# Regrouping of the per-chunk key/key and key/query score matmuls in `prepare`, with the PSUM layout and the multiplies that consume it

A Trainium2 kernel in Tile, reviewed for correctness before it was run.

## The reference

~~~python
import jax, jax.numpy as jnp
from jax import lax
import numpy as np
D_MODEL = 1024
BATCH = 1
SEQ = 128
DEPTH = 1
DEC_BATCH = 1
DEC_SEQ = 512
PAST_LEN = 128
GRID_W = 64
H_A = 8
DK = 64
DV = 64
W_A = H_A * DV
W_B = 512
CONV_W = 3
CHUNK = 64
D_FF = ((8 * D_MODEL // 3 + 255) // 256) * 256
N_IN = 3 * H_A * DK + W_A + 2 * H_A + 2 * H_A + 3 * W_B + 2 * D_MODEL
SPLITS = tuple(np.cumsum([3 * H_A * DK, W_A, 2 * H_A, 2 * H_A, 3 * W_B]).tolist())
EPS = 1e-6
kernel_name = "hybrid_deltanet_shortconv_diffusion_step"
def rms_norm(x, g):
    xf = x.astype(jnp.float32)
    y = xf * lax.rsqrt(jnp.mean(xf * xf, axis=-1, keepdims=True) + EPS)
    return (y * g.astype(jnp.float32)).astype(x.dtype)
def l2norm(t):
    return t * lax.rsqrt(jnp.sum(t * t, axis=-1, keepdims=True) + EPS)
def conv_centred(x, w, n_rows):
    b, t, ch = x.shape
    xr = x.reshape(b * n_rows, t // n_rows, ch)
    y = lax.conv_general_dilated(xr, w[:, None, :].astype(x.dtype), window_strides=(1,),
                                 padding=((CONV_W // 2, CONV_W // 2),),
                                 dimension_numbers=('NWC', 'WIO', 'NWC'),
                                 feature_group_count=ch)
    return y.reshape(b, t, ch)
def gated_delta_chunked(q, k, v, beta, g, s0):
    b, h, t, _ = q.shape
    n = t // CHUNK
    rs = lambda a: a.reshape(b, h, n, CHUNK, *a.shape[3:])
    q, k, v, beta, g = rs(q), rs(k), rs(v), rs(beta), rs(g)
    g = jnp.cumsum(g, axis=-1)
    tri_incl = jnp.tril(jnp.ones((CHUNK, CHUNK), bool))
    tri_strict = jnp.tril(jnp.ones((CHUNK, CHUNK), bool), -1)
    diff = g[..., :, None] - g[..., None, :]
    decay = jnp.where(tri_incl, jnp.exp(jnp.where(tri_incl, diff, 0.0)), 0.0)
    kb = k * beta[..., None]
    lower = jnp.where(tri_strict, jnp.einsum('bhncd,bhned->bhnce', kb, k) * decay, 0.0)
    eye = jnp.eye(CHUNK, dtype=jnp.float32)
    tmat = lax.linalg.triangular_solve(eye + lower, jnp.broadcast_to(eye, lower.shape),
                                       left_side=True, lower=True)
    u = jnp.einsum('bhnce,bhned->bhncd', tmat, v * beta[..., None])
    w = jnp.einsum('bhnce,bhned->bhncd', tmat, kb * jnp.exp(g)[..., None])
    attn = jnp.where(tri_incl, jnp.einsum('bhncd,bhned->bhnce', q, k) * decay, 0.0)
    g_last = g[..., -1]
    k_tail = k * jnp.exp(g_last[..., None] - g)[..., None]
    q_head = q * jnp.exp(g)[..., None]
    def step(s, xs):
        q_c, w_c, u_c, a_c, k_c, gl = xs
        v_new = u_c - jnp.einsum('bhcd,bhde->bhce', w_c, s)
        o = jnp.einsum('bhcd,bhde->bhce', q_c, s) + jnp.einsum('bhce,bhed->bhcd', a_c, v_new)
        s = s * jnp.exp(gl)[..., None, None] + jnp.einsum('bhcd,bhce->bhde', k_c, v_new)
        return s, o
    mv = lambda a: jnp.moveaxis(a, 2, 0)
    s_fin, o = lax.scan(step, s0, (mv(q_head), mv(w), mv(u), mv(attn), mv(k_tail), mv(g_last)))
    o = jnp.moveaxis(o, 0, 2).reshape(b, h, t, -1)
    return o, s_fin
def mixing(h, s0, n_rows, w_in, conv_qkv, a_log, dt_bias, onorm, conv_sc, w_br_a, w_br_b, w_out):
    b, t, _ = h.shape
    p = h @ w_in
    qkv, z, beta, a, sc, gates = jnp.split(p, SPLITS, axis=-1)
    qkv = jax.nn.silu(conv_centred(qkv, conv_qkv, n_rows))
    q, k, v = jnp.split(qkv, 3, axis=-1)
    heads = lambda x, d: x.reshape(b, t, H_A, d).transpose(0, 2, 1, 3).astype(jnp.float32)
    q = l2norm(heads(q, DK)) * (DK ** -0.5)
    k = l2norm(heads(k, DK))
    v = heads(v, DV)
    dirs = lambda x: x.astype(jnp.float32).reshape(b, t, 2, H_A).transpose(2, 0, 3, 1)
    beta = jax.nn.sigmoid(dirs(beta))
    g = -jnp.exp(a_log.astype(jnp.float32))[:, None, :, None] * jax.nn.softplus(
        dirs(a) + dt_bias.astype(jnp.float32)[:, None, :, None])
    s0 = s0.astype(jnp.float32)
    o_f, s_f = gated_delta_chunked(q, k, v, beta[0], g[0], s0[:, 0])
    fl = lambda x: jnp.flip(x, axis=2)
    o_b, s_b = gated_delta_chunked(fl(q), fl(k), fl(v), fl(beta[1]), fl(g[1]), s0[:, 1])
    o = (o_f + fl(o_b)).transpose(0, 2, 1, 3)
    o = o * lax.rsqrt(jnp.mean(o * o, axis=-1, keepdims=True) + EPS) * onorm.astype(jnp.float32)
    o = (o * jax.nn.silu(z.astype(jnp.float32).reshape(b, t, H_A, DV))).reshape(b, t, W_A)
    y_a = o.astype(h.dtype) @ w_br_a
    bg, cg, xs = jnp.split(sc, 3, axis=-1)
    y_b = (bg * conv_centred(cg * xs, conv_sc, n_rows)) @ w_br_b
    ga, gb = jnp.split(gates, 2, axis=-1)
    m = jax.nn.sigmoid(ga) * y_a + jax.nn.sigmoid(gb) * y_b
    return m @ w_out, jnp.stack([s_f, s_b], axis=1)
def layer(x, mod, s0, n_rows, norm_gains, w_in, conv_qkv, a_log, dt_bias, onorm, conv_sc,
          w_br_a, w_br_b, w_out, w_ffn_in, w_ffn_out):
    sh1, sc1, gt1, sh2, sc2, gt2 = jnp.split(mod[:, None, :], 6, axis=-1)
    h = rms_norm(x, norm_gains[0]) * (1 + sc1) + sh1
    y, s_fin = mixing(h, s0, n_rows, w_in, conv_qkv, a_log, dt_bias, onorm, conv_sc,
                      w_br_a, w_br_b, w_out)
    x = x + gt1 * rms_norm(y, norm_gains[1])
    h = rms_norm(x, norm_gains[2]) * (1 + sc2) + sh2
    gate, up = jnp.split(h @ w_ffn_in, 2, axis=-1)
    y = (jax.nn.silu(gate) * up) @ w_ffn_out
    x = x + gt2 * rms_norm(y, norm_gains[3])
    return x, s_fin
def setup_inputs(seed: int = 0) -> dict:
    key = jax.random.key(seed)
    ks = jax.random.split(key, 20)
    nrm = lambda k, shape, s: jax.random.normal(k, shape, jnp.float32) * s
    dt = jnp.exp(jax.random.uniform(ks[10], (DEPTH, 2, H_A), jnp.float32,
                                    np.log(1e-3), np.log(1e-1)))
    return {
        "x_prompt": nrm(ks[0], (BATCH, SEQ, D_MODEL), 1.0),
        "x_sample": nrm(ks[1], (DEC_BATCH, DEC_SEQ, D_MODEL), 1.0),
        "state_delta": nrm(ks[2], (DEC_BATCH, DEPTH, 2, H_A, DK, DV), 0.05),
        "c": nrm(ks[3], (DEC_BATCH, D_MODEL), 1.0),
        "c_ctx": nrm(ks[4], (D_MODEL,), 1.0),
        "w_mod": nrm(ks[5], (DEPTH, D_MODEL, 6 * D_MODEL), 0.5 * D_MODEL ** -0.5),
        "b_mod": nrm(ks[6], (DEPTH, 6 * D_MODEL), 0.02),
        "norm_gains": 1.0 + nrm(ks[7], (DEPTH, 4, D_MODEL), 0.02),
        "w_in": nrm(ks[8], (DEPTH, D_MODEL, N_IN), D_MODEL ** -0.5),
        "conv_qkv": nrm(ks[9], (DEPTH, CONV_W, 3 * H_A * DK), CONV_W ** -0.5),
        "a_log": jnp.log(jax.random.uniform(ks[11], (DEPTH, 2, H_A), jnp.float32, 1.0, 16.0)),
        "dt_bias": dt + jnp.log(-jnp.expm1(-dt)),
        "onorm": 1.0 + nrm(ks[12], (DEPTH, DV), 0.02),
        "conv_sc": nrm(ks[13], (DEPTH, CONV_W, W_B), CONV_W ** -0.5),
        "w_branch_a": nrm(ks[14], (DEPTH, W_A, D_MODEL), W_A ** -0.5),
        "w_branch_b": nrm(ks[15], (DEPTH, W_B, D_MODEL), W_B ** -0.5),
        "w_out": nrm(ks[16], (DEPTH, D_MODEL, D_MODEL), D_MODEL ** -0.5),
        "w_ffn_in": nrm(ks[17], (DEPTH, D_MODEL, 2 * D_FF), D_MODEL ** -0.5),
        "w_ffn_out": nrm(ks[18], (DEPTH, D_FF, D_MODEL), D_FF ** -0.5),
    }
def reference(x_prompt, x_sample, state_delta, c, c_ctx, w_mod, b_mod, norm_gains, w_in,
              conv_qkv, a_log, dt_bias, onorm, conv_sc, w_branch_a, w_branch_b, w_out,
              w_ffn_in, w_ffn_out):
    rows = x_sample.shape[1] // GRID_W
    y_p = x_prompt
    s_zero = jnp.zeros((x_prompt.shape[0], 2, H_A, DK, DV), jnp.float32)
    new_states = []
    for l in range(DEPTH):
        mod_ctx = (jax.nn.silu(c_ctx) @ w_mod[l] + b_mod[l])[None, :]
        y_p, s_fin = layer(y_p, mod_ctx, s_zero, 1, norm_gains[l], w_in[l], conv_qkv[l],
                           a_log[l], dt_bias[l], onorm[l], conv_sc[l], w_branch_a[l],
                           w_branch_b[l], w_out[l], w_ffn_in[l], w_ffn_out[l])
        new_states.append(s_fin)
    new_state_delta = jnp.stack(new_states, axis=1).astype(x_prompt.dtype)
    y_s = x_sample
    for l in range(DEPTH):
        mod_lat = jax.nn.silu(c) @ w_mod[l] + b_mod[l]
        y_s, _ = layer(y_s, mod_lat, state_delta[:, l], rows, norm_gains[l], w_in[l],
                       conv_qkv[l], a_log[l], dt_bias[l], onorm[l], conv_sc[l],
                       w_branch_a[l], w_branch_b[l], w_out[l], w_ffn_in[l], w_ffn_out[l])
    return (y_p, y_s, new_state_delta)
_drawn_inputs = setup_inputs
def setup_inputs(seed=0):
    import zlib
    import numpy as np
    out = dict(_drawn_inputs(seed))
    spreads = {}
    factors = {'state_delta': 8.0, 'onorm': 8.0}
    for name, (base, spread) in spreads.items():
        noise = np.random.default_rng([zlib.crc32(name.encode()), seed]).standard_normal(out[name].shape)
        drawn = base * np.exp(spread * noise) if base else spread * noise
        out[name] = __import__('jax').numpy.asarray(drawn.astype(out[name].dtype))
    for name, factor in factors.items():
        out[name] = (out[name] * factor).astype(out[name].dtype)
    return out
~~~

## The kernel before

This version passed the check below.

Parts that the change does not touch are left out, as marked.

~~~python
import itertools
from contextlib import ExitStack, nullcontext
import numpy as np
import concourse.bass as bass
import concourse.tile as tile
from concourse import mybir
F32 = mybir.dt.float32
F32R = mybir.dt.float32r
I32 = mybir.dt.int32
AF = mybir.ActivationFunctionType
ALU = mybir.AluOpType
AX = mybir.AxisListType
PSUM = bass.MemoryType.PSUM
DRAM = bass.MemoryType.DRAM
P = 128
D = 1024
KT = D // P
CTX = 128
LAT = 512
TOK = CTX + LAT
NT = TOK // P
HALF = TOK // 2
H = 8
DK = 64
NPAIR = 4
W = 512
DFF = 2816
FT = DFF // P
EPS = 1e-6
NEG = -1.0e30
NIN_T = 45
class Kernel:
# ... lines 33 to 38 left out
    def split(self, raw, shape, tag, pool=None, bufs=None, urgent=True, low=None, high=None):
# ... lines 40 to 42 left out
        hi = pool.tile(shape, F32R, name=tag + "h", tag=tag + "h", **kw)
        lo = pool.tile(shape, F32R, name=tag + "l", tag=tag + "l", **kw)
# ... lines 45 to 50 left out
    def load_w(self, src, shape, pool=None, urgent=True):
        raw = self.rpool.tile(shape, F32, name="wr", tag="wr", bufs=self.nraw)
        self.nc.sync.dma_start(out=raw, in_=src)
        return self.split(raw, shape, "w", pool, urgent=urgent)
    def rsqrt(self, out, x, pool, n, tag):
        nc = self.nc
        xh = pool.tile([P, n], F32, name=tag + "xh", tag=tag + "xh")
        t = pool.tile([P, n], F32, name=tag + "t", tag=tag + "t")
# ... lines 59 to 66 left out
    def mm3(self, out, ah, al, bh, bl, start, stop):
        mm = self.nc.tensor.matmul
        mm(out, lhsT=ah, rhs=bh, start=start, stop=False)
        mm(out, lhsT=ah, rhs=bl, start=False, stop=False)
        mm(out, lhsT=al, rhs=bh, start=False, stop=stop)
    def gemm_cm(self, w, xT, half, kt=KT):
        sl = half if isinstance(half, slice) else slice(half * HALF, (half + 1) * HALF)
        ps = self.psd.tile([P, 512], F32, name="d", tag="d")[:, 0:sl.stop - sl.start]
# ... lines 75 to 78 left out
    def constants(self):
        nc = self.nc
        c = self.cst
        ones = c.tile([P, P], F32, name="ones")
        nc.gpsimd.memset(ones, 1.0)
        self.ones = ones
        self.onesr = c.tile([P, P], F32R, name="onesr")
        nc.vector.tensor_copy(out=self.onesr, in_=ones)
        ident = c.tile([P, P], F32, name="ident")
# ... lines 88 to 90 left out
        tri = c.tile([P, 4, P], F32, name="tri")
# ... lines 92 to 98 left out
        self.epst = c.tile([P, 1], F32, name="epst")
        nc.gpsimd.memset(self.epst, EPS)
        selb = c.tile([5, 2, P], F32, name="selb")
        nc.sync.dma_start(out=selb, in_=self.I["sel"])
        self.selb = selb
        taps = c.tile([P, 3, 12], F32, name="taps")
        nc.sync.dma_start(out=taps, in_=self.I["conv_qkv"])
        self.taps = taps
        tapsc = c.tile([P, 3, 4], F32, name="tapsc")
        nc.sync.dma_start(out=tapsc, in_=self.I["conv_sc"])
        self.tapsc = tapsc
        gains = c.tile([P, 4, KT], F32, name="gains")
        nc.sync.dma_start(out=gains, in_=self.I["gains_cm"])
        self.gains = gains
        on = c.tile([P, 1], F32, name="onorm")
        nc.sync.dma_start(out=on, in_=self.I["onorm"])
        self.onorm = on
    def cond(self):
        nc = self.nc
        cv = self.cst.tile([P, KT, 2], F32, name="cv")
        nc.sync.dma_start(out=cv, in_=self.I["c2"])
        th = self.cst.tile([P, KT, 2], F32, name="cth")
# ... lines 121 to 123 left out
        cs = self.cst.tile([P, KT, 4], F32R, name="cs")
# ... lines 125 to 127 left out
        cz = self.cst.tile([P, KT, 4], F32, name="cz")
# ... lines 129 to 131 left out
    def mod_job(self, blk, alloc, finish, load=None):
# ... lines 133 to 142 left out
        for h in range(2):
            row = self.cst.tile([5, 512], F32, name="mrow", tag="mrow", bufs=2)
# ... lines 145 to 148 left out
    def cm_finish(self, out, alloc=None):
        nc = self.nc
        def f(h, row):
            ps = alloc() if alloc else self.psd.tile([P, 512], F32, name="d", tag="d")
            for k in range(4):
                nc.tensor.matmul(ps[:, 2 * k:2 * k + 2], lhsT=row[:, k * P:(k + 1) * P], rhs=self.selb[:, :, 0],
                                 start=True, stop=True)
            nc.scalar.copy(out=out[:, 4 * h:4 * h + 4, :], in_=ps[:, 0:8].rearrange("p (k v) -> p k v", v=2))
        return f
# ... lines 158 to 173 left out
    def sum_rows(self, out, acc, s, m):
        mm = self.nc.tensor.matmul
        if isinstance(acc, tuple):
            mm(out, lhsT=self.onesr[:, 0:m], rhs=acc[0][:, s], start=True, stop=False)
            mm(out, lhsT=self.onesr[:, 0:m], rhs=acc[1][:, s], start=False, stop=True)
        else:
            mm(out, lhsT=self.ones[:, 0:m], rhs=acc[:, s], start=True, stop=True)
    def gate_rows(self, out, gain, g, alloc, parts=None):
        nc = self.nc
# ... lines 183 to 192 left out
    def cm_rows(self, out, pool, alloc, parts=None):
        nc = self.nc
        def f(v, acc):
            row = pool.tile([1, D], F32, name="crow", tag="crow", bufs=1)
            scr = self.dram.tile([D], F32, name="cscr", tag="cscr", bufs=4)
# ... lines 198 to 213 left out
    def rstd(self, xs, pool, tag, eps=EPS, scale=1.0 / D):
        nc = self.nc
        acc = pool.tile([P, len(xs)], F32, name=tag + "acc", tag=tag + "acc", bufs=2)
        for i, x in enumerate(xs):
            junk = pool.tile([P, x.shape[-1]], F32, name="njunk", tag="njunk", bufs=1)
# ... lines 219 to 222 left out
    def rstd_of(self, ss, pool, tag, eps=EPS, scale=1.0 / D):
        nc = self.nc
        v, xh, t, r = (pool.tile([P, 1], F32, name=tag + n, tag=tag + n, bufs=2) for n in ("v", "xh", "t", "r"))
# ... lines 226 to 233 left out
    def gates(self, hT, w):
        nc = self.nc
        c = self.gat
        rows = self.da.tile([P, TOK], F32, name="barows", tag="t25")
# ... lines 238 to 240 left out
        pw = self.psw.tile([P, 1024], F32, name="w", tag="w")
        for t in range(NT):
            nc.tensor.transpose(pw[:, t * P:(t + 1) * P], rows[:, t * P:(t + 1) * P], self.ident)
        par = c.tile([P, 2, 16], F32, name="par")
        nc.sync.dma_start(out=par[:, 0, :], in_=self.I["dt_bias"].broadcast_to([P, 16]))
        nc.sync.dma_start(out=par[:, 1, :], in_=self.I["a_log"].broadcast_to([P, 16]))
        nc.scalar.activation(out=par[:, 1, :], in_=par[:, 1, :], func=AF.Exp)
        gtmp = self.da.tile([P, 4, NT, 32], F32, name="gtmp", tag="t25")
        x, u, w1, l = (gtmp[:, i] for i in range(4))
        pv = pw[:, 0:TOK].rearrange("p (t x) -> p t x", x=P)
        nc.vector.tensor_tensor(out=x[:, :, 0:16], in0=par[:, 0, :].unsqueeze(1).broadcast_to([P, NT, 16]),
                                in1=pv[:, :, 0:16], op=ALU.add)
        nc.vector.tensor_scalar(out=x[:, :, 16:32], in0=pv[:, :, 16:32], scalar1=-1.0, scalar2=None, op0=ALU.mult)
        nc.vector.scalar_tensor_tensor(out=u, in0=x, scalar=-1.0, in1=x, op0=ALU.mult, op1=ALU.max)
        nc.scalar.activation(out=u, in_=u, func=AF.Exp, scale=-1.0)
# ... lines 256 to 261 left out
        g = c.tile([P, 2, NT, H], F32, name="g")
        lnb = c.tile([P, 2, NT, H], F32, name="lnb")
        for d in range(2):
            nc.vector.scalar_tensor_tensor(out=g[:, d], in0=x[:, :, d * 8:d * 8 + 8], scalar=-1.0,
                                           in1=par[:, 1, d * 8:d * 8 + 8].unsqueeze(1).broadcast_to([P, NT, H]),
                                           op0=ALU.mult, op1=ALU.mult)
            nc.vector.tensor_scalar(out=lnb[:, d], in0=x[:, :, 16 + d * 8:24 + d * 8], scalar1=-1.0,
                                    scalar2=None, op0=ALU.mult)
        n = NT * H
        pg = self.psw.tile([P, 1024], F32, name="w", tag="w")
        for d in range(2):
            gd = g[:, d].rearrange("p t h -> p (t h)")
            nc.tensor.matmul(pg[:, d * n:(d + 1) * n], lhsT=self.tri[:, d, :], rhs=gd, start=True, stop=True)
            nc.tensor.matmul(pg[:, 512 + d * n:512 + (d + 1) * n], lhsT=self.tri[:, 2 + d, :], rhs=gd,
                             start=True, stop=True)
        G = c.tile([P, 2, NT, H], F32, name="G")
        fl = lambda a: a.rearrange("p d t h -> p (d t h)")
        nc.vector.tensor_copy(out=fl(G), in_=pg[:, 0:2 * n])
        GB = c.tile([P, 2, NT, H], F32, name="GB")
        nc.vector.tensor_tensor(out=fl(GB), in0=fl(G), in1=fl(lnb), op=ALU.add)
        eGB = c.tile([P, 2, NT, H], F32, name="eGB")
        nc.scalar.activation(out=eGB, in_=GB, func=AF.Exp)
        eT = c.tile([P, 2, NT, H], F32, name="eT")
        nc.scalar.activation(out=fl(eT), in_=pg[:, 512:512 + 2 * n], func=AF.Exp)
        beta = c.tile([P, 2, NT, H], F32, name="beta")
        nc.scalar.activation(out=beta, in_=lnb, func=AF.Exp)
        pl = self.psw.tile([P, 1024], F32, name="w", tag="w")
        for c2 in range(2):
            hs, os = slice(c2 * 64, c2 * 64 + 64), slice(64 - c2 * 64, 128 - c2 * 64)
            for d in range(2):
                nc.tensor.matmul(pl[os, d * 512:d * 512 + n], lhsT=self.ones[hs, 0:64],
                                 rhs=g[hs, d].rearrange("p t h -> p (t h)"), start=True, stop=True)
        egl = c.tile([P, 2, NT, H], F32, name="egl")
        for d in range(2):
            nc.scalar.activation(out=egl[:, d].rearrange("p t h -> p (t h)"), in_=pl[:, d * 512:d * 512 + n],
                                 func=AF.Exp)
        pr = self.psw.tile([P, 1024], F32, name="w", tag="w")
        rsb = self.da.tile([P, TOK], F32, name="rsb", tag="t25")
        for t in range(NT):
            s = slice(t * P, (t + 1) * P)
            nc.tensor.matmul(pr[0:8, s], lhsT=g[:, 0, t, :], rhs=self.tri[:, 0, :], start=True, stop=True)
            nc.tensor.matmul(pr[32:40, s], lhsT=g[:, 1, t, :], rhs=self.tri[:, 1, :], start=True, stop=True)
            nc.tensor.matmul(pr[64:72, s], lhsT=g[:, 1, t, :], rhs=self.tri[:, 1, :], start=True, stop=False)
            nc.tensor.matmul(pr[64:72, s], lhsT=lnb[:, 1, t, :], rhs=self.ident, start=False, stop=True)
        scr = self.dram.tile([3, 2, H, NT, 64], F32, name="scr")
        for i in range(3):
# ... lines 308 to 312 left out
        scre = self.dram.tile([2, H, TOK], F32, name="scre")
# ... lines 314 to 334 left out
    def qkv(self, p, hT):
        nc = self.nc
        out = []
        for j in (1, 0, 2):
            w = self.load_w(self.I["w_in"][1 + 3 * p + j], [P, KT, P])
            i = 4 * j + p
            y = self.da.tile([P, TOK], F32, name="cm", tag="cm", bufs=4)
# ... lines 342 to 350 left out
    def prepare(self, p, qkv):
        nc, dn, dc, g = self.nc, self.da, self.dc, self.g
        mm = nc.tensor.matmul
        h2 = slice(2 * p, 2 * p + 2)
        bc = lambda a, n: a.unsqueeze(len(a.shape)).broadcast_to(list(a.shape) + [n])
        T5 = lambda a: a.rearrange("p (t h x) -> p t h x", t=NT, h=2)
        tok = {}
        for j in (1, 0, 2):
            pw = self.psw.tile([P, 1024], F32, name="w", tag="w")
            for t in range(NT):
                nc.tensor.transpose(pw[:, t * P:(t + 1) * P], qkv[j][:, t * P:(t + 1) * P], self.ident)
            x = dn.tile([P, TOK], F32, name="tk", tag="t25")
            (nc.scalar.copy, nc.scalar.copy, nc.scalar.copy)[j](out=x, in_=pw[:, 0:TOK])
            tok[j] = x
        q, k, v = (tok[j] for j in range(3))
        ss = dn.tile([P, 2, NT * 2], F32, name="ss")
        for j in range(2):
            sq = dn.tile([P, TOK], F32, name="sq", tag="t25")
# ... lines 369 to 372 left out
        rn = dn.tile([P, 2, NT * 2], F32, name="rn")
# ... lines 374 to 377 left out
        fac = dn.tile([P, 2, 2, NT, 2], F32, name="fac")
# ... lines 379 to 381 left out
        qh = dn.tile([P, TOK], F32, name="qh", tag="t25")
        kh = dn.tile([P, TOK], F32, name="kh", tag="t25")
        nc.vector.tensor_tensor(out=T5(kh), in0=T5(k), in1=bc(rk, 64), op=ALU.mult)
        nc.gpsimd.tensor_tensor(out=T5(qh), in0=T5(q), in1=bc(rq, 64), op=ALU.mult)
        half = lambda c2: slice(c2 * 64, c2 * 64 + 64)
        KU = dc.tile([P, 2, 2, NT, 2, 64], F32, name="KU")
        RS = dc.tile([P, 2, 2, NT, 2, 64], F32, name="RS")
        AQ = dc.tile([P, 2, 2, 2, NT, 64], F32, name="AQ")
        for c2 in range(2):
            s = half(1 - c2)
            for d in range(2):
                nc.gpsimd.tensor_tensor(out=KU[s, d, c2], in1=bc(g["egl"][s, d, :, h2], 64),
                                        in0=self.ident[s, s].unsqueeze(1).unsqueeze(1).broadcast_to([64, NT, 2, 64]),
                                        op=ALU.mult)
        kt = dc.tile([P, 2, NT, 2, 64], F32, name="kt")
        kl = dn.tile([P, 2, NT, 2, 64], F32, name="kl")
        bv = dn.tile([P, 2, NT, 2, 64], F32, name="bv")
        for d in range(2):
            nc.vector.tensor_tensor(out=kt[:, d], in0=T5(k), in1=bc(fac[:, 0, d], 64), op=ALU.mult)
            nc.gpsimd.tensor_tensor(out=kl[:, d], in0=T5(k), in1=bc(fac[:, 1, d], 64), op=ALU.mult)
            nc.vector.tensor_tensor(out=bv[:, d], in0=T5(v), in1=bc(g["beta"][:, d, :, h2], 64), op=ALU.mult)
        fl = lambda a: a.rearrange("p d t h x -> p d (t h x)")
        for c2 in range(2):
            nc.gpsimd.dma_start(out=fl(KU[half(c2), :, c2]), in_=fl(kl[half(c2)]))
            nc.gpsimd.dma_start(out=fl(RS[half(c2), :, c2]), in_=fl(bv[half(c2)]))
        kqT = dn.tile([P, 2, TOK], F32, name="kqT", tag="kb")
        for j, x in enumerate((kh, qh)):
            pw = self.psw.tile([P, 1024], F32, name="w", tag="w")
            for t in range(NT):
                nc.tensor.transpose(pw[:, t * P:(t + 1) * P], x[:, t * P:(t + 1) * P], self.ident)
            nc.scalar.copy(out=kqT[:, j, :], in_=pw[:, 0:TOK])
        qtT = dn.tile([P, 2, TOK], F32, name="qtT")
        for hd in range(2):
            nc.sync.dma_start(out=qtT[half(hd)], in_=g["scre"][:, 2 * p + hd].unsqueeze(0).broadcast_to([64, 2, TOK]))
        for d in range(2):
            nc.vector.tensor_tensor(out=qtT[:, d], in0=kqT[:, 1], in1=qtT[:, d], op=ALU.mult)
        qv = qtT.rearrange("p d (t c x) -> p d t c x", c=2, x=64)
        for hd in range(2):
            for c2 in range(2):
                for d in range(2):
                    nc.gpsimd.dma_start(out=AQ[half(1 - c2), d, c2, hd], in_=qv[half(hd), d, :, c2])
        em = dn.tile([P, 2, 2, NT, 64], F32, name="em")
        ea = dn.tile([P, 2, 2, NT, 64], F32, name="ea")
        for c2 in range(2):
            for t_, d, i in ((em, 0, 0), (em, 1, 2), (ea, 0, 0), (ea, 1, 1)):
                nc.sync.dma_start(out=t_[c2 * 64:c2 * 64 + 64, d].rearrange("p h t x -> p (h t x)"),
                                  in_=g["scr"][i, c2, h2].rearrange("h t x -> (h t x)").unsqueeze(0).broadcast_to([64, TOK]))
        pc = lambda a, d: bc(g[a][:, d, :, h2].rearrange("p t h -> p h t"), 64)
        sub = lambda e, o, a, b: e.tensor_tensor(out=o, in0=a, in1=b, op=ALU.subtract)
        sub(nc.vector, em[:, 0], pc("GB", 0), em[:, 0])
        sub(nc.vector, em[:, 1], em[:, 1], pc("G", 1))
        sub(nc.gpsimd, ea[:, 0], ea[:, 0], pc("G", 0))
        sub(nc.vector, ea[:, 1], ea[:, 1], pc("G", 1))
        fm = lambda a: a.rearrange("p h t x -> p (h t) x")
        for c2 in range(2):
            s = slice(c2 * 64, c2 * 64 + 64)
            o = em[s].rearrange("p d h t x -> p (d h t) x")
            nc.gpsimd.affine_select(out=o, in_=o, pattern=[[0, 20], [-1, 64]], compare_op=ALU.is_gt, fill=NEG,
                                    base=0, channel_multiplier=1)
            o = fm(ea[s, 0])
            nc.gpsimd.affine_select(out=o, in_=o, pattern=[[0, 10], [1, 64]], compare_op=ALU.is_ge, fill=NEG,
                                    base=0, channel_multiplier=-1)
            o = fm(ea[s, 1])
            nc.gpsimd.affine_select(out=o, in_=o, pattern=[[0, 10], [-1, 64]], compare_op=ALU.is_ge, fill=NEG,
                                    base=0, channel_multiplier=1)
        nc.scalar.activation(out=em, in_=em, func=AF.Exp)
        nc.scalar.activation(out=ea, in_=ea, func=AF.Exp)
        kq3 = kqT.rearrange("p j (n x) -> p j n x", x=64)
        for hd in range(2):
            hs = slice(hd * 64, hd * 64 + 64)
            pw = self.psw.tile([P, 1024], F32, name="w", tag="w")
            for t in range(NT):
                for c2 in range(2):
                    n = 2 * t + c2
                    mm(pw[c2 * 64:c2 * 64 + 64, t * P:(t + 1) * P], lhsT=kq3[hs, 0, n, :], rhs=kq3[hs, :, n, :],
                       start=True, stop=True)
            pv = pw[:, 0:TOK].rearrange("p (t j x) -> p j t x", j=2, x=64)
            for d in range(2):
                nc.vector.tensor_tensor(out=em[:, d, hd], in0=em[:, d, hd], in1=pv[:, 0], op=ALU.mult)
            for d in range(2):
                nc.vector.tensor_tensor(out=ea[:, d, hd], in0=ea[:, d, hd], in1=pv[:, 1], op=ALU.mult)
        for c2 in range(2):
            nc.gpsimd.dma_start(out=AQ[half(c2), :, c2].rearrange("p d h t x -> p d (h t x)"),
                              in_=ea[half(c2)].rearrange("p d h t x -> p d (h t x)"))
        Md, EW = self.Md, self.EW
        emv = em.rearrange("p d h t x -> p (d h t) x")
        Ev = [EW[:, :, c2].rearrange("p d h t x -> p d (h t) x") for c2 in range(2)]
        quad = [(c2, b, slice(c2 * 64 + b * 32, c2 * 64 + b * 32 + 32)) for c2 in range(2) for b in range(2)]
        for c2, b, s in quad:
            cp = (nc.vector.tensor_copy, nc.scalar.copy)[b]
            cp(out=Md[s, 0:20], in_=emv[s, :, b * 32:b * 32 + 32])
        B = dn.tile([P, 32, 32], F32, name="blk", tag="kb")
        X = dn.tile([P, 32, 32], F32, name="X")
        tmp = dn.tile([P, 256], F32, name="otmp")
        nc.vector.transpose(out=B.rearrange("q r x -> q x r"), in_=Md.rearrange("p m x -> p x m"))
        nc.vector.tensor_scalar(out=X, in0=B, scalar1=-1.0, scalar2=None, op0=ALU.mult)
        nc.vector.memset(X.rearrange("q r x -> q (r x)")[:, 0:32 * 32:33], 1.0)
        for j in range(1, 31):
            n = 31 - j
            t = tmp[:, 0:n * j].rearrange("q (a b) -> q a b", b=j)
            nc.vector.tensor_tensor(out=t, in0=B[:, j + 1:32, j:j + 1].broadcast_to([P, n, j]),
                                    in1=X[:, j:j + 1, 0:j].broadcast_to([P, n, j]), op=ALU.mult)
            nc.vector.tensor_tensor(out=X[:, j + 1:32, 0:j], in0=X[:, j + 1:32, 0:j], in1=t, op=ALU.subtract)
        RT = dn.tile([P, 32, 32], F32, name="RT", tag="kb")
        R = dn.tile([P, 32, 32], F32, name="R")
        nc.vector.transpose(out=RT.rearrange("p m x -> p x m"), in_=X)
        nc.vector.transpose(out=R.rearrange("p m x -> p x m"), in_=X.rearrange("q r x -> q x r"))
        for c2, b, s in quad:
            nc.scalar.copy(out=Ev[c2][s, 0, :, b * 32:b * 32 + 32], in_=RT[s, 0:10])
            nc.scalar.copy(out=Ev[c2][s, 1, :, b * 32:b * 32 + 32], in_=R[s, 10:20])
        pw = self.psv.tile([P, 1024], F32, name="v", tag="v")
        Y = dn.tile([P, 20, 32], F32, name="Y")
        for m in range(20):
            for c2 in range(2):
                s0 = slice(c2 * 64, c2 * 64 + 32)
                s1 = slice(c2 * 64 + 32, c2 * 64 + 64)
                mm(pw[s0, m * 32:m * 32 + 32], lhsT=emv[s1, m, 0:32], rhs=RT[s1, m, :], start=True, stop=True,
                   tile_position=(c2 * 64 + 32, c2 * 64))
        for c2 in range(2):
            s0 = slice(c2 * 64, c2 * 64 + 32)
            cp = (nc.scalar.copy, nc.scalar.copy)[c2]
            cp(out=Y[s0].rearrange("p m x -> p (m x)"), in_=pw[s0, 0:TOK])
        pw = self.psv.tile([P, 1024], F32, name="v", tag="v")
        quads = [(c2, slice(c2 * 64, c2 * 64 + 32), slice(c2 * 64 + 32, c2 * 64 + 64)) for c2 in range(2)]
        for m in range(10):
            for c2, s0, s1 in quads:
                o = slice(m * 32, m * 32 + 32)
                mm(pw[s0, o], lhsT=R[s0, m], rhs=Y[s0, m], start=True, stop=True, tile_position=(c2 * 64, c2 * 64))
                mm(pw[s1, o], lhsT=Y[s0, 10 + m], rhs=R[s0, 10 + m], start=True, stop=True,
                   tile_position=(c2 * 64, c2 * 64 + 32))
        for c2, s0, s1 in quads:
            nc.scalar.activation(out=Ev[c2][s0, 0, :, 32:64], in_=pw[s0, 0:320].rearrange("p (m x) -> p m x", x=32),
                                 func=AF.Copy, scale=-1.0)
            nc.vector.tensor_scalar(out=Ev[c2][s1, 1, :, 0:32], in0=pw[s1, 0:320].rearrange("p (m x) -> p m x", x=32),
                                    scalar1=-1.0, scalar2=None, op0=ALU.mult)
        return dict(kt=kt, KU=KU, R=RS, AQ=AQ)
    def scan(self, p, pre):
        nc, dn, EW = self.nc, self.dc, self.EW
        kt, KU, R, AQ = (pre[n] for n in ("kt", "KU", "R", "AQ"))
        mm = nc.tensor.matmul
        h2 = slice(2 * p, 2 * p + 2)
        half = lambda c2: slice(c2 * 64, c2 * 64 + 64)
        bc = lambda a, n: a.unsqueeze(len(a.shape)).broadcast_to(list(a.shape) + [n])
        for d in range(2):
            pw = self.psv.tile([P, 1024], F32, name="v", tag="v")
            for hd in range(2):
                for t in range(NT):
                    for c2 in range(2):
                        s, o = half(c2), half(1 - c2)
                        i = (hd * NT + t) * 64
                        mm(pw[o, i:i + 64], lhsT=kt[s, d, t, hd, :], rhs=EW[s, d, c2, hd, t, :], start=True, stop=True)
            for c2 in range(2):
                o = half(1 - c2)
                dst = EW[o, d, c2].rearrange("p h t x -> p (h t x)")
                if d:
                    nc.vector.tensor_scalar(out=dst, in0=pw[o, 0:TOK], scalar1=-1.0, scalar2=None, op0=ALU.mult)
                else:
                    nc.scalar.activation(out=dst, in_=pw[o, 0:TOK], func=AF.Copy, scale=-1.0)
        st = self.I["state"]
        for d in range(2):
# ... lines 542 to 544 left out
        SF = dn.tile([P, 2, 64], F32, name="SF")
        cp = (nc.scalar.copy, nc.vector.tensor_copy)
        for s_ in range(8):
            ps = self.pss.tile([P, 512], F32, name="s", tag="s")
            par = (s_ % 2, 1 - s_ % 2)
            lat = (1 + s_ // 2, 4 - s_ // 2)
            ts = lambda d: ([0] if s_ < 2 else []) + [lat[d]]
            sel = lambda d: slice(0, lat[d] + 1, lat[d]) if s_ < 2 else slice(lat[d], lat[d] + 1)
            n = len(ts(0))
            def both(off, w):
                for x in range(n):
                    for hd in range(2):
                        for d in range(2):
                            o, t, c2 = off + x * 128 + hd * 64, ts(d)[x], par[d]
                            mm(ps[half(c2), o:o + 64], lhsT=w(d, c2, t, hd), rhs=R[:, d, c2, t, hd, :], start=True, stop=True)
            both(0, lambda d, c2, t, hd: EW[:, d, c2, hd, t, :])
            for d in range(2):
                c2 = par[d]
                cp[d](out=R[half(c2), d, c2, sel(d)].rearrange("p t h x -> p t (h x)"),
                      in_=ps[half(c2), 0:n * 128].rearrange("p (t x) -> p t x", x=128))
            if s_ == 7:
                continue
            both(256, lambda d, c2, t, hd: KU[:, d, c2, t, hd, :])
            for d in range(2):
                c2 = par[d]
                nxt = R[half(c2), d, 1 - c2]
                pn = ps[half(c2), 256:256 + n * 128].rearrange("p (t x) -> p t x", x=128)
# ... lines 572 to 580 left out
        po = self.psv.tile([P, 1024], F32, name="v", tag="v")
        for t in (2, 3, 1, 4, 0):
            for hd in range(2):
                i = (t * 2 + hd) * 64
                for d in range(2):
                    for c2 in range(2):
                        mm(po[half(c2), i:i + 64], lhsT=AQ[:, d, c2, hd, t, :], rhs=R[:, d, c2, t, hd, :],
                           start=(d == 0), stop=(d == 1))
        sq = dn.tile([P, TOK], F32, name="sq", tag="o25")
        nc.scalar.activation(out=sq, in_=po[:, 0:TOK], func=AF.Square)
        so = dn.tile([P, NT * 2], F32, name="so")
        nc.vector.tensor_reduce(out=so, in_=sq.rearrange("p (a x) -> p a x", x=64), axis=AX.X, op=ALU.add)
        nc.vector.tensor_scalar(out=so, in0=so, scalar1=1.0 / 64, scalar2=EPS, op0=ALU.mult, op1=ALU.add)
        ro = dn.tile([P, NT * 2], F32, name="ro")
        self.rsqrt(ro, so, dn, NT * 2, "on")
        ob = dn.tile([P, TOK], F32, name="ob", tag="o25")
        nc.vector.tensor_tensor(out=ob.rearrange("p (a x) -> p a x", x=64), in0=bc(ro, 64),
                                in1=po[:, 0:TOK].rearrange("p (a x) -> p a x", x=64), op=ALU.mult)
        pw = self.psv.tile([P, 1024], F32, name="v", tag="v")
        for t in range(NT):
            nc.tensor.transpose(pw[:, t * P:(t + 1) * P], ob[:, t * P:(t + 1) * P], self.ident)
        nc.vector.scalar_tensor_tensor(out=self.zf[:, p, :], in0=pw[:, 0:TOK], scalar=self.onorm, in1=self.zf[:, p, :],
                                       op0=ALU.mult, op1=ALU.mult)
    def zgate(self, p, hT):
# ... lines 605 to 611 left out
    def short(self, i, hT):
# ... lines 613 to 615 left out
        cx = ab.tile([P, TOK], F32, name="cx", tag="dt", bufs=2)
        y = ab.tile([P, TOK], F32, name="cy", tag="dt", bufs=2)
# ... lines 618 to 627 left out
        nc.vector.tensor_scalar(out=y, in0=cx, scalar1=self.tapsc[:, 1, i:i + 1], scalar2=None, op0=ALU.mult)
        self.conv(cx, self.tapsc, i, y, 0, 10, True)
        wb = self.load_w(self.I["w_in"][19 + 3 * i], [P, KT, P])
        for h in range(2):
# ... lines 632 to 636 left out
    def gate_th(self, i, hT):
        nc = self.nc
        w = self.load_w(self.I["w_in"][29 + i], [P, KT, P])
        t = self.ab.tile([P, TOK], F32, name="gt", tag="dt", bufs=2)
# ... lines 641 to 645 left out
    def run(self):
        nc, tc, I, O = self.nc, self.tc, self.I, self.O
        pool = lambda st, name, bufs=1, **kw: st.enter_context(
            tc.tile_pool(name=name, bufs=bufs, **({} if kw.get("space") == DRAM else {"reuse_waits": "tile"}), **kw))
# ... lines 650 to 659 left out
        hT = [hp.tile([P, KT, TOK], F32R, name=f"hT{i}") for i in range(2)]
        self.zf = zp.tile([P, 4, TOK], F32, name="zf")
        self.ybd = self.dram.tile([4, P, TOK], F32, name="ybd")
        self.thd = self.dram.tile([16, P, TOK], F32, name="thd")
        x1d = self.dram.tile([NT, P, D], F32, name="x1d")
        xrow = lambda t: I["x_prompt"] if t == 0 else I["x_sample"][(t - 1) * P:t * P]
        cm = {n: self.cst.tile([P, KT, 2], F32, name=n) for n in ("sh1", "sc1", "sh2", "sc2", "s1", "s2")}
        with ExitStack() as st:
# ... lines 668 to 670 left out
            ma = lambda: psm.tile([P, 512], F32, name="m", tag="m")
            pri = lambda n: tc.high_priority(offset=n)
            def mod_load(blk, h):
                row = xp.tile([5, 512], F32, name="mrow", tag="mrow", bufs=4)
                nc.gpsimd.dma_start(out=row[4:5, :], in_=I["b_mod"][blk, :, h * 512:(h + 1) * 512])
                raws = []
                for kk in range(KT // 2):
                    raw = xp.tile([P, 2, 512], F32, name="mr", tag="mr", bufs=9)
# ... lines 679 to 683 left out
            def mod_mm(raws, direct):
                ps = ma()
                for kk, raw in enumerate(raws):
                    sp = None if kk in direct else self.split(raw, [P, 2, 512], "ms", xp, 4, True, lows[kk], highs[kk])
                    for i in range(2):
                        k = 2 * kk + i
# ... lines 690 to 696 left out
            def mod_end(h, out, ps, row):
                nc.scalar.copy(out=row[0:4, :], in_=ps[0:4, :])
                self.cm_finish(out, lambda: psn.tile([P, 512], F32, name="n", tag="n"))(h, row)
# ... lines 700 to 714 left out
            def norms():
                for t in range(NT):
                    r = self.rstd([xs[t]], xp, "n1")
                    nc.vector.tensor_scalar(out=xs[t], in0=xs[t], scalar1=r, scalar2=None, op0=ALU.mult)
                    for g in range(2):
                        ps = psn.tile([P, 512], F32, name="n", tag="n")
# ... lines 721 to 725 left out
            xT = xp.tile([P, KT, TOK], F32, name="xT")
            with tc.manual_schedule(engines={mybir.EngineType.SP}):
                with pri(200000):
                    self.cond()
                    xs = []
                    for t in range(NT):
                        x = xp.tile([P, D], F32, name=f"x{t}")
# ... lines 733 to 756 left out
        class Tags:
            def __init__(s, p, n):
                s.p, s.n = p, n
            def tile(s, shape, dt, name=None, tag=None, bufs=None):
                tag = tag or name
                return s.p.tile(shape, dt, name=name, tag=tag, bufs=bufs or s.n.get(tag, 1))
# ... lines 763 to 767 left out
        self.EW = self.dc.tile([P, 2, 2, 2, NT, 64], F32, name="EW")
        nc.gpsimd.memset(self.EW, 0.0)
        self.Md = da.tile([P, 32, 32], F32, name="Md")
# ... lines 771 to 801 left out
        ma = lambda: psm.tile([P, 512], F32, name="m", tag="m")
        parts = lambda acc: self.split(acc, [P, D], "cp", mb, 1, urgent=False)
        rows2 = lambda p: [p.tile([P, D], F32, name="gacc", tag="gacc", bufs=2) for _ in range(2)]
        raws = lambda p, n: lambda: p.tile([P, D], F32, name="wr", tag="wr", bufs=n)
# ... lines 806 to 845 left out
        fd = lambda: self.psd.tile([P, 512], F32, name="d", tag="d")
# ... lines 847 to 852 left out
        gt1 = gp.tile([P, 2, D], F32, name="gt1")
        fill = self.row_job(2, rows2(bp0), raws(bp, 5), self.gate_rows(gt1, 1, bp0.tile([P, D], F32, name="grow"), fd,
                                                                lambda acc: self.split(acc, [P, D], "cp", bp0, 1, urgent=False)))
        mh = mp.tile([P, KT, TOK], F32R, name="mh")
        ml = mp.tile([P, KT, TOK], F32R, name="ml")
        ybr = bp.tile([P, 4, TOK], F32, name="ybr")
# ... lines 859 to 861 left out
        for j in range(KT):
            wb = self.load_w(I["w_br"][j], [P, 8, P])
            th = []
            for n in range(2):
                t_ = bp0.tile([P, TOK], F32, name="bth", tag="bth", bufs=4)
# ... lines 867 to 893 left out
        sq = bp.tile([P, NT, 4], F32, name="sq2")
        high = lambda: tc.high_priority(offset=100000)
        def load_o(src):
            raw = self.rpool.tile([P, 2, 512], F32, name="wr", tag="wr", bufs=self.nraw)
# ... lines 898 to 901 left out
        zx, xs = zp.tile([P, 4 * TOK], F32, name="zf"), {}
        quad = lambda: hp.tile([P, 4, TOK], F32, name="hq", tag="hq", bufs=2)
        f = [quad(), quad()]
        def prod(t, h):
# ... lines 906 to 908 left out
            acc = psa.tile([P, 512], F32, name="acc", tag="acc")
# ... lines 910 to 914 left out
        def evac(t, h, acc):
                o = slice(h * 512, (h + 1) * 512)
                if h == 0:
                    ys[t] = bp.tile([P, D], F32, name="yt", tag="yt", bufs=3)
# ... lines 919 to 922 left out
        def some(ts, h):
            accs = [psa.tile([P, 512], F32, name="acc", tag="acc") for _ in ts]
            for k in range(KT):
                w = ws[h][k // 2]
                for t, acc in zip(ts, accs):
                    s = slice(t * P, (t + 1) * P)
                    self.mm3(acc, mh[:, k, s], ml[:, k, s], w[0][:, k % 2], w[1][:, k % 2], k == 0, k == KT - 1)
            with high():
                for t, acc in zip(ts, accs):
                    evac(t, h, acc)
        def load_x(t):
# ... lines 934 to 964 left out
        EARLY = 4
# ... lines 966 to 977 left out
        def slot():
            pl = next(weights)
            t = [pl.tile([P, KT, P], F32R, name="w" + x, tag="w" + x) for x in "hl"]
            return [[x[:, 4 * n:4 * n + 4] for x in t] for n in range(2)]
        raw_turn = itertools.count()
        def load_j(j, n=2):
            raw = []
            for i in range(n):
                r = (self.rpool, wg)[next(raw_turn) // 2 % 2].tile([P, KT, P], F32, name="wr", tag="wr", bufs=2)
# ... lines 987 to 989 left out
        def prepare(j, early=False):
            g, u = load_j(j)
            S = [wg.tile([P, 4, P], F32, name="S", tag="S", bufs=4) for _ in range(4)]
# ... lines 993 to 1024 left out
        def block(ps, A, B, start):
            for k in range(4):
                for n, (x, y) in enumerate(((0, 0), (0, 1), (1, 0))):
                    nc.tensor.matmul(ps, lhsT=A[x][:, k], rhs=B[y][:, k], start=start and k == 0 and n == 0,
                                     stop=k == 3 and n == 2, skip_group_check=True)
        acc = lambda: psa.tile([P, 512], F32, name="acc", tag="acc")[:, 0:HALF]
        tmp = lambda n: wg.tile([P, HALF], F32, name=n, tag=n, bufs=2 if n == "u2" else 1)
        def early_1(j):
            g, = load_j(j, 1)
            x = slot()
            o = saved[j] = dict(A=acc(), A12=x[1], p1=wg.tile([P, HALF], F32, name=f"early{j}"))
            halves(x[0], g[:, K1])
            halves(x[1], g[:, K2])
            block(o["A"], x[0], B11, True)
            with high():
                nc.scalar.copy(out=o["p1"], in_=o["A"])
# ... lines 1041 to 1045 left out
        def first(j):
            o = prepared[j]
            A, C = acc(), acc()
            if j in saved:
                p1, u = saved[j]["p1"], tmp("u2")
                block(A, o["S2"], T2, True)
                with high():
                    add(u, p1, A)
            else:
                p1, u = tmp("p1"), None
                block(A, o["A11"], B11, True)
                with high():
                    nc.scalar.copy(out=p1, in_=A)
            block(C, o["S1"], T1, True)
            return dict(o=o, A=A, C=C, p1=p1, u2=u)
        def second(j, v):
# ... lines 1062 to 1073 left out
            B = fd()[:, 0:HALF]
            block(B, o["A12"], B21, True)
            with high():
                add(act[j][:, ta], v["p1"], B)
# ... lines 1078 to 1097 left out
        with tc.manual_schedule(engines={mybir.EngineType.PE}):
# ... lines 1099 to 1103 left out
            act = [fp.tile([P, TOK], F32, name=f"act{j}") for j in range(10)]
# ... lines 1105 to 1109 left out
            T1, T2, T4 = ([tx.tile([P, 4, HALF], F32R, name=f"T{n}{x}") for x in "hl"] for n in (1, 2, 4))
# ... lines 1111 to 1114 left out
            q = zp.tile([P, 4, TOK], F32, name="zf")
# ... lines 1116 to 1134 left out
        gt2 = fq.tile([P, 2, D], F32, name="gt2")
        fill = self.row_job(5, rows2(fq), raws(self.rpool, 2), self.gate_rows(gt2, 3, fq.tile([P, D], F32, name="grow2"), fd,
                                                                      lambda acc: self.split(acc, [P, D], "w", next(pools), urgent=False)))
        y0 = fq.tile([P, NT, 512], F32, name="y0")
        sq = fq.tile([P, NT, 2], F32, name="sq4")
        def load_f(src):
            raw = self.rpool.tile([P, 2, 512], F32, name="wr", tag="wr", bufs=self.nraw)
# ... lines 1142 to 1145 left out
        def split_act(kk):
            for k in (2 * kk, 2 * kk + 1):
                a = sp.tile([P, 2, TOK], F32R, name="as", tag="as", bufs=12)
# ... lines 1149 to 1158 left out
        TAIL = 4
        NK = FT // 2
        acc = [psa.tile([P, 512], F32, name="acc", tag="acc") for _ in range(NT)]
# ... lines 1162 to 1169 left out
        for t in range(NT):
            junk = fq.tile([P, 512], F32, name="junk", tag="junk", bufs=1)
            nc.scalar.activation(out=junk, in_=acc[t], func=AF.Square, accum_out=sq[:, t, 0:1])
            nc.vector.tensor_tensor(out=y0[:, t, :], in0=gt2[:, min(t, 1), 0:512], in1=acc[t], op=ALU.mult)
        acc = [psa.tile([P, 512], F32, name="acc", tag="acc") for _ in range(NT)]
# ... lines 1175 to 1185 left out
        for t in range(NT):
            for kk, w in zip(order[-TAIL:], ws):
                part(acc[t], w, kk, t, order)
            with tc.high_priority(offset=100000):
                xx = fq.tile([P, D], F32, name="fx", tag="fx", bufs=2)
                nc.sync.dma_start(out=xx, in_=x1d[t])
                junk = fq.tile([P, 512], F32, name="junk", tag="junk", bufs=1)
                nc.scalar.activation(out=junk, in_=acc[t], func=AF.Square, accum_out=sq[:, t, 1:2])
                o = fq.tile([P, 512], F32, name="fo", tag="fo", bufs=2)
# ... lines 1195 to 1254 left out
_OUTS = {"y_prompt": (CTX, D), "y_sample": (LAT, D), "state": (2, H, DK, DK)}
def build(nc, arrays, dbg=None):
    ins = {n: nc.dram_tensor(f"in_{n}_dram", a.shape, mybir.dt.from_np(a.dtype), kind="ExternalInput").ap()
           for n, a in arrays.items()}
    outs = {n: nc.dram_tensor(f"out_{n}_dram", s, F32, kind="ExternalOutput").ap() for n, s in _OUTS.items()}
# ... lines 1260 to 1271 left out
~~~

## The change

The score matmuls contract over 64 rows and write 64 partitions, so each uses one quarter of the PE array. The new loop issues them in diagonal pairs: head 0 on one column half and head 1 on the other, so that neighbouring matmuls share neither rows nor columns and can overlap. Time tiles are taken as a group of four and a group of one. In the four-tile group each head fills one bank of the two-bank PSUM tile, and each vector multiply now covers both heads.

~~~diff
--- before.py
+++ after.py
@@ -446,21 +446,23 @@
                                     base=0, channel_multiplier=1)
         nc.scalar.activation(out=em, in_=em, func=AF.Exp)
         nc.scalar.activation(out=ea, in_=ea, func=AF.Exp)
         kq3 = kqT.rearrange("p j (n x) -> p j n x", x=64)
-        for hd in range(2):
-            hs = slice(hd * 64, hd * 64 + 64)
+        for ts in (slice(0, 4), slice(4, 5)):
+            m = ts.stop - ts.start
             pw = self.psw.tile([P, 1024], F32, name="w", tag="w")
-            for t in range(NT):
-                for c2 in range(2):
-                    n = 2 * t + c2
-                    mm(pw[c2 * 64:c2 * 64 + 64, t * P:(t + 1) * P], lhsT=kq3[hs, 0, n, :], rhs=kq3[hs, :, n, :],
-                       start=True, stop=True)
-            pv = pw[:, 0:TOK].rearrange("p (t j x) -> p j t x", j=2, x=64)
-            for d in range(2):
-                nc.vector.tensor_tensor(out=em[:, d, hd], in0=em[:, d, hd], in1=pv[:, 0], op=ALU.mult)
-            for d in range(2):
-                nc.vector.tensor_tensor(out=ea[:, d, hd], in0=ea[:, d, hd], in1=pv[:, 1], op=ALU.mult)
+            for par in range(2):
+                for t in range(m):
+                    for hd, c2 in ((0, par), (1, 1 - par)):
+                        hs = slice(hd * 64, hd * 64 + 64)
+                        n = 2 * (ts.start + t) + c2
+                        i = (hd * m + t) * P
+                        mm(pw[c2 * 64:c2 * 64 + 64, i:i + P], lhsT=kq3[hs, 0, n, :], rhs=kq3[hs, :, n, :],
+                           start=True, stop=True)
+            pv = pw[:, 0:2 * m * P].rearrange("p (h t j x) -> p j h t x", h=2, j=2, x=64)
+            for e, j in ((em, 0), (ea, 1)):
+                for d in range(2):
+                    nc.vector.tensor_tensor(out=e[:, d, :, ts], in0=e[:, d, :, ts], in1=pv[:, j], op=ALU.mult)
         for c2 in range(2):
             nc.gpsimd.dma_start(out=AQ[half(c2), :, c2].rearrange("p d h t x -> p d (h t x)"),
                               in_=ea[half(c2)].rearrange("p d h t x -> p d (h t x)"))
         Md, EW = self.Md, self.EW
~~~

## The check

The check is the build for the chip, then a run in the instruction-level simulator with its race detector on. The run must end, and the outputs must be finite and agree with the reference within bounds. The ways it can end:

A. it passes
B. a data race: two accesses to the same memory (SBUF, PSUM or DRAM) that nothing orders, a PSUM bank conflict among them
C. a semaphore race: a wait that different increments can meet, or an increment or clear that is not ordered with a wait and can change what the wait sees
D. deadlock or hang: instructions wait on each other for ever, whether the build finds the cycle, the simulator stops, or the run times out
E. NaN or inf turns up in an output or on the way
F. wrong values: finite, but they differ from the reference by more than the check allows
G. a read of memory that was never written or still holds another tile's data, or an access out of bounds
H. the build refuses the kernel: no space, an operand or instruction that the hardware rules do not allow, or a check of the builder such as low-precision accumulation
I. the chip stops the program with an error

## The review, before the run

**Coverage and indices.** `ts` takes `slice(0, 4)` and `slice(4, 5)`, so m is 4, then 1, and all five tiles are visited. For each t, `par` 0 gives (hd, c2) = (0,0), (1,1), and `par` 1 gives (0,1), (1,0). All four combinations appear once: 16 matmuls, then 4, which equals the old 2·5·2 = 20. The chunk index `n = 2 * (ts.start + t) + c2` equals the old `2 * t + c2` and reaches at most 9 of 10.

**PSUM columns.** `i = (hd * m + t) * P`. With m=4, head 0 uses columns 0..511 (first bank) and head 1 uses 512..1023 (second bank). The last slice ends at 1024, the tile's width. With m=1 the slices are 0..127 and 128..255. Every slice is 128 wide on a 128 boundary, so none crosses a bank.

**Unwritten reads.** The multiplies read `pw[:, 0:2 * m * P]`, which is 1024 or 256 columns. Both c2 halves of every slice are written before that, so nothing stale is read.

**Flags.** Every matmul has `start=True, stop=True`. Clearing the written bits of a bank and quadrant harms no open sum, and no group is left pending. The old loop also put several such matmuls in one bank.

**View and layout.** `"p (h t j x) -> p j h t x"` with h=2, j=2, x=64 leaves t = m, matching `(hd * m + t) * 128 + j * 64 + x`. `pv[:, j]` is [128, 2, m, 64]; `e[:, d, :, ts]` on [P, 2, 2, NT, 64] has the same shape. Three free dimensions for `tensor_tensor` are already used by `sub(nc.vector, em[:, 0], ...)`. One input is in PSUM and one in SBUF. A read across two banks already occurs in `pw[:, 0:TOK]`.

**Values.** `em` takes j=0 (key·key) and `ea` takes j=1 (key·query), as before. The two `ts` ranges are disjoint in t, so each element is multiplied once. Operands and fp32 contraction are unchanged.

**Ordering.** Tile derives the waits: both `exp` activations precede the in-place multiplies, and the multiplies precede the `AQ` DMA and the `Md` copies. The vector engine reads `pw` only after that tile's matmuls.

**Slots.** There are still two `psw` tiles of tag `w`, each released after four multiplies instead of after its head's four. Allocation order is unchanged, so no new slot cycle appears.

**Names.** `m`, `par`, `ts`, `e`, `j`, `i` and `n` are plain locals. Later loops rebind those they need, and the lambdas take their own arguments. `p`, `g` and `h2` survive.

**Operand rules.** The four tile positions (0,0), (0,64), (64,0), (64,64) were all used by the old loop without an explicit `tile_position`.

**Least trusted place: the trip with m=1.** With m=4, bank 0 is fed only from rows 0–63 and bank 1 only from rows 64–127. With m=1 both heads share the first bank. The order is (rows 0, parts 0), (rows 64, parts 64), (rows 0, parts 64), (rows 64, parts 0). The second and third use different row tiles and write the same bank on partitions 64–127, with nothing between them.

The Trainium skill's "PSUM — Partial Sum Buffer" reports that such writes from different row tiles can collide on silicon, with status 1004. This is a real hardware hazard, and separate banks for the two heads in the tail would remove it.

The outputs are at disjoint columns, 0..127 and 128..255. Both instructions are on the PE queue, and the skill's "TensorE: Matmul & The Clock Gate" says matmuls start and complete in program order. A race detector that orders accesses by engine queue and semaphore therefore has no unordered pair. Only explicit modelling of row-tile concurrency would flag this trip, and no code shown settles whether the simulator has it.

Chances: A 0.80, B 0.11, C 0.01, D 0.01, E 0.01, F 0.02, G 0.01, H 0.02, I 0.01.

Forecast: A.

## The result

The version failed with a data race.

~~~text
PsumBankConflict: PSUM bank conflict (core 0): PE WRITE(w_1041) and the earlier PE WRITE(w_1041) both use PSUM bank 6, partitions 64-95, and nothing orders them: the earlier instruction is PE instruction #590 and engine PE is only synchronized with PE instructions through #562. PSUM collision: two Tensor Engine matmuls from different row tiles (stationary operands at SBUF partitions 64 and 0, tiling mode 64x64) write the same PSUM bank quadrant (partitions 64-127 and 64-127) without ordering. The PE array runs different row tiles of one tiling mode concurrently; on trn2 this is NRT error 1004 (PSUM_COLLISION) at 4 or more fp32 columns per matmul and silently wrong sums at 1-2 columns. Order the two with a semaphore wait, or put them on different banks. (neuron-cc's scheduler fences such pairs, in a pass concourse does not run; Tile serializes the accesses to each PSUM bank.)
Prior Instruction I-1043 :  PE Matmult out=[dt.float32@w_1041_set+65664:[[1024, 64], [1, 128]]] in=[dt.float32@kqT_958_set+82496:[[1280, 64], [640, 2], [1, 64]], dt.float32@kqT_958_set+82496:[[1280, 64], [1, 64]]] start_tensor_calc=True stop_tensor_calc=True tile_size=(64, 64) tile_position=(64, 64) 
Current Instruction I-1044 :  PE Matmult out=[dt.float32@w_1041_set+65536:[[1024, 64], [1, 128]]] in=[dt.float32@kqT_958_set+576:[[1280, 64], [640, 2], [1, 64]], dt.float32@kqT_958_set+576:[[1280, 64], [1, 64]]] start_tensor_calc=True stop_tensor_calc=True tile_size=(64, 64) tile_position=(0, 64) 
~~~

## The repair

A later version passed the same check. Against the failing version:

~~~diff
--- before.py
+++ after.py
@@ -449,22 +449,22 @@
         kq3 = kqT.rearrange("p j (n x) -> p j n x", x=64)
         for ts in (slice(0, 4), slice(4, 5)):
             m = ts.stop - ts.start
             pw = self.psw.tile([P, 1024], F32, name="w", tag="w")
             for par in range(2):
                 for t in range(m):
                     for hd, c2 in ((0, par), (1, 1 - par)):
                         hs = slice(hd * 64, hd * 64 + 64)
                         n = 2 * (ts.start + t) + c2
-                        i = (hd * m + t) * P
+                        i = hd * 512 + t * P
                         mm(pw[c2 * 64:c2 * 64 + 64, i:i + P], lhsT=kq3[hs, 0, n, :], rhs=kq3[hs, :, n, :],
                            start=True, stop=True)
-            pv = pw[:, 0:2 * m * P].rearrange("p (h t j x) -> p j h t x", h=2, j=2, x=64)
+            pv = pw.rearrange("p (h t j x) -> p j h t x", h=2, j=2, x=64)[:, :, :, 0:m]
             for e, j in ((em, 0), (ea, 1)):
                 for d in range(2):
                     nc.vector.tensor_tensor(out=e[:, d, :, ts], in0=e[:, d, :, ts], in1=pv[:, j], op=ALU.mult)
         for c2 in range(2):
             nc.gpsimd.dma_start(out=AQ[half(c2), :, c2].rearrange("p d h t x -> p d (h t x)"),
                               in_=ea[half(c2)].rearrange("p d h t x -> p d (h t x)"))
         Md, EW = self.Md, self.EW
         emv = em.rearrange("p d h t x -> p (d h t) x")
         Ev = [EW[:, :, c2].rearrange("p d h t x -> p d (h t) x") for c2 in range(2)]
~~~

## Why

**The fault.** Two lines make it together:

`for ts in (slice(0, 4), slice(4, 5)):`

`i = (hd * m + t) * P`

The head's column offset is `hd * m * 128`. With m = 4 that is 0 or 512. A PSUM bank holds 512 fp32 columns, so head 0 fills the first bank and head 1 the second. With m = 1 the offset is 0 or 128, so both heads write the first bank.

The head also picks the rows of the PE array: `hs = slice(hd * 64, hd * 64 + 64)` gives row tile 0 or row tile 64. On the short trip, one bank therefore receives matmuls from both row tiles. The issue order there, with t = 0 and P = 128, is:

1. hd 0, c2 0: rows 0, partitions 0–63, columns 0–127
2. hd 1, c2 1: rows 64, partitions 64–127, columns 128–255
3. hd 0, c2 1: rows 0, partitions 64–127, columns 0–127
4. hd 1, c2 0: rows 64, partitions 0–63, columns 128–255

Steps 2 and 3 meet in the same bank on partitions 64–127.

**The message names that pair.** The tile's row is 1024 elements and `kqT`'s is 1280.

- The prior output offset is 65664 = 64·1024 + 128: partition 64, column 128. Its input offset is 82496 = 64·1280 + 576: rows 64, n = 576/64 = 9. Its position is (64, 64). This is step 2, since n = 2·(4 + 0) + 1 = 9.
- The current output offset is 65536: partition 64, column 0. Its input offset is 576: rows 0, n = 9. Its position is (0, 64). This is step 3.

The columns are disjoint, so neither write is addressed to the other's columns. The conflict is over bank and quadrant. Nothing lies between the two: the vector reads come after all four matmuls, and PE is "only synchronized with PE instructions through #562", while the earlier write is #590.

The old loop kept `hd` outermost and took a fresh `pw` for each head. Every matmul into one tile then came from one row tile, and the pair could not arise. Steps 1 and 4 form a second pair of the same kind on partitions 0–63. The message shown does not mention it.

**The repair.** `i = hd * 512 + t * P` removes the fault. For m = 4 it equals the old expression. For m = 1 it moves head 1 to columns 512–639, the second bank. Each bank then receives one row tile on both trips. This is one of the two remedies the message offers, "or put them on different banks", and it is a cure: the two writers no longer share a bank, and nothing is hidden from the checker.

The `pv` line does not remove the race by itself, but the first line needs it. The old view, `pw[:, 0:2 * m * P]`, would read columns 0–255 on the short trip, where 128–255 are now unwritten. The new view has a head stride of 512 columns and takes `[:, :, :, 0:m]`, which is exactly what was written. No other line changed.

**Not settled.** The message says that Tile serializes the accesses to each PSUM bank, yet it found this pair unordered. Why no wait was placed between two writes on one engine is not shown. Which call of `prepare` was running is not shown either. A semaphore wait between the two, the message's other remedy, was not run.

## On a chip

Yes, very likely: the Trainium skill's "PSUM — Partial Sum Buffer" reports that two TensorE writes from different row tiles of one tiling mode into one bank and quadrant raise error 1004 at four or more fp32 columns per matmul, and these write 128 each. It says the hardware neither arbitrates nor stalls such collisions. This kernel was not run on a chip, so how often the two would overlap in time is not shown.

## The review in hindsight

The review named the cause exactly but chose another letter. It picked the m=1 trip as the least trusted place, wrote out the four matmuls in order, and said that the second and third "use different row tiles and write the same bank on partitions 64–127, with nothing between them". It also named the remedy that the repair uses. It then gave B only 0.11.

The step that went wrong is: "A race detector that orders accesses by engine queue and semaphore therefore has no unordered pair." The forecast rested on a checker of that kind, for which a shared queue with in-order start and completion orders two writes; the one that ran did not accept that order. In-order starts and ends still allow both to be in flight at once. The regrouping relies on that: the intent says neighbouring matmuls "can overlap". The measured collision that the review cited also occurs between matmuls on that same engine.

The check listed a PSUM bank conflict among its races. With the hazard called "real" and offsets 0 and 128 both below 512, B deserved far more weight. The review said that no code shown settled whether the simulator models this, yet its forecast assumed the checker's silence.

## What to carry to other kernels

When small matmuls of one tiling mode are reordered so that different row tiles run side by side, list for each PSUM bank and quadrant which stationary start partitions write it; there should be one, or a wait or an explicit drain between them. Work the offset out for the shortest group as well: a stride that depends on the group's size can fill whole banks on the full trip and fold two writers into one bank on the remainder. Issue order on the PE and disjoint columns do not separate such writes.
